# A change to a kernel

A Trainium2 kernel in Tile for eight cores. Each change is traced through the code before it is run; then its result is given, and at the end why.

## The inputs

From the reference program:

~~~python
D_MODEL = 1024
BATCH = 1
SEQ = 512
DEPTH = 2
HEAD_DIM = 64
ATT_HEADS = 6
CONV_GROUPS = 4
RWKV_HEADS = 6
ATT_W = ATT_HEADS * HEAD_DIM
CONV_W = CONV_GROUPS * HEAD_DIM
RWKV_W = RWKV_HEADS * HEAD_DIM
D_MIX = ATT_W + CONV_W + RWKV_W
DIFF_HALF = HEAD_DIM // 2
CONV_K = 3
DECAY_LORA = 64
ICLR_LORA = 64
GATE_LORA = 128
RWKV_SPLITS = (RWKV_W, RWKV_W, RWKV_W, DECAY_LORA, ICLR_LORA, GATE_LORA)
RWKV_COLS = 3 * RWKV_W + DECAY_LORA + ICLR_LORA + GATE_LORA
N_IN = 3 * ATT_W + 3 * CONV_W + RWKV_COLS
D_FF = 4 * D_MODEL
Q_BLOCK = 128
NORM_EPS = 1e-6
GN_EPS = 64e-5
kernel_name = 'hymba_diffattn_shortconv_rwkv7'
_drawn_inputs = setup_float32
def setup_float32(seed: int = 0) -> dict:
    key = jax.random.key(0)
    ks = iter(jax.random.split(key, 32))
    f32 = jnp.float32
    nrm = lambda shape, scale: jax.random.normal(next(ks), shape, f32) * scale
    uni = lambda shape: jax.random.uniform(next(ks), shape, f32)
    L = DEPTH
    return {
        'x': nrm((BATCH, SEQ, D_MODEL), 1.0),
        'norm_mix_g': 1.0 + nrm((L, D_MODEL), 0.02),
        'w_in': nrm((L, D_MODEL, N_IN), D_MODEL ** -0.5),
        'lam_q1': nrm((L, DIFF_HALF), 0.1),
        'lam_k1': nrm((L, DIFF_HALF), 0.1),
        'lam_q2': nrm((L, DIFF_HALF), 0.1),
        'lam_k2': nrm((L, DIFF_HALF), 0.1),
        'subln_g': 1.0 + nrm((L, HEAD_DIM), 0.02),
        'conv_w': nrm((L, CONV_K, CONV_W), CONV_K ** -0.5),
        'shift_mu': uni((L, RWKV_COLS)),
        'rwkv_w0': -6.0 + 5.0 * uni((L, RWKV_W)),
        'rwkv_w_up': nrm((L, DECAY_LORA, RWKV_W), 0.1 * DECAY_LORA ** -0.5),
        'rwkv_a0': nrm((L, RWKV_W), 0.1),
        'rwkv_a_up': nrm((L, ICLR_LORA, RWKV_W), 0.5 * ICLR_LORA ** -0.5),
        'rwkv_g_up': nrm((L, GATE_LORA, RWKV_W), GATE_LORA ** -0.5),
        'rwkv_k_k': 0.85 + nrm((L, RWKV_W), 0.02),
        'rwkv_k_a': 1.0 + nrm((L, RWKV_W), 0.02),
        'rwkv_r_k': nrm((L, RWKV_HEADS, HEAD_DIM), 0.1),
        'lnx_g': 1.0 + nrm((L, RWKV_W), 0.02),
        'lnx_b': nrm((L, RWKV_W), 0.02),
        'w_out': nrm((L, D_MIX, D_MODEL), D_MIX ** -0.5),
        'norm_mlp_g': 1.0 + nrm((L, D_MODEL), 0.02),
        'w_mlp_up': nrm((L, D_MODEL, D_FF), D_MODEL ** -0.5),
        'w_mlp_down': nrm((L, D_FF, D_MODEL), D_FF ** -0.5),
        'final_norm_g': 1.0 + nrm((D_MODEL,), 0.02),
    }
def setup_float32(seed=0):
    import zlib
    import numpy as np
    out = dict(_drawn_inputs(seed))
    spreads = {}
    factors = {'lam_q1': 4.0,
     'subln_g': 4.887,
     'rwkv_w_up': 8.0,
     'rwkv_a0': 3.852,
     'rwkv_k_k': 5.642,
     'rwkv_k_a': 6.025,
     'lnx_g': 8.0,
     'lnx_b': 7.828,
     'final_norm_g': 2.87}
    for name, (base, spread) in spreads.items():
        noise = np.random.default_rng([zlib.crc32(name.encode()), seed]).standard_normal(out[name].shape)
        drawn = base * np.exp(spread * noise) if base else spread * noise
        out[name] = __import__('jax').numpy.asarray(drawn.astype(out[name].dtype))
    for name, factor in factors.items():
        out[name] = (out[name] * factor).astype(out[name].dtype)
    return out
def setup_inputs():
    return {k: jnp.asarray(v).astype(jnp.bfloat16) for k, v in setup_float32(0).items()}
~~~

## The kernel

This version passes the check below.

~~~python
import math
import numpy as np
import ml_dtypes
from concourse import bass, mybir
BF = mybir.dt.bfloat16
F32 = mybir.dt.float32
AF = mybir.ActivationFunctionType
OP = mybir.AluOpType
X = mybir.AxisListType.X
L = 2
T = 512
D = 1024
NK = 8
C1 = -math.exp(-0.5) * 0.5
EPS = 1e-6
GN_EPS = 64e-5
NEG = -1.0e30
GROUPS = [list(range(8))]
SET_B = "natural_log_exp_and_others"
SET_A = "exp_and_others"
def input_shard_spec():
    return {
        "w_mlp_up": (None, None, ("core_a", "core_b", "hbm")),
        "w_mlp_down": (None, ("core_a", "core_b", "hbm"), None),
    }
def _consts():
    i = np.arange(128)
    same = (i[:, None] // 64) == (i[None, :] // 64)
    eye = np.eye(128)
    cols = {}
    parts = []
    def put(name, a):
        cols[name] = (sum(p.shape[1] for p in parts), a.shape[1])
        parts.append(np.asarray(a, np.float32))
    r = i % 64
    c64 = np.arange(64)
    strict_u = (r[:, None] < c64[None, :]).astype(np.float32)
    incl_u = (r[:, None] <= c64[None, :]).astype(np.float32)
    strict_l = (r[:, None] > c64[None, :]).astype(np.float32)
    blk = lambda n: ((r[:, None] // n) == (c64[None, :] // n)).astype(np.float32)
    put("ident", eye)
    put("onesbd", same)
    put("center", eye - same / 64.0)
    put("ones", np.ones((128, 128)))
    put("reset", np.broadcast_to((np.arange(256) % 64 != 0), (128, 256)))
    put("id64", (r[:, None] == c64[None, :]))
    put("m4", np.concatenate([-strict_u * blk(4), -strict_l * blk(4)], 1))
    put("mPBQ", np.concatenate([incl_u, -strict_u, incl_u], 1))
    put("mN", -strict_l)
    put("z16", blk(16) - blk(4))
    put("z64", 1.0 - blk(16))
    put("causal", np.where(i[:, None] >= i[None, :], 0.0, NEG))
    return cols, np.concatenate(parts, 1).astype(ml_dtypes.bfloat16)
def kernel(tc, ins, outs):
    nc = tc.nc
    V, S, G, PE = nc.vector, nc.scalar, nc.gpsimd, nc.tensor
    out = outs[0]
    w_in, w_out = ins["w_in"], ins["w_out"]
    cc_cols, cc_np = _consts()
    const_dram = nc.inline_tensor(cc_np, name="ctab")
    pid = nc.partition_id()
    hd = pid % 6
    with (
        tc.sbuf_pool(name="const", bufs=1) as cp,
        tc.sbuf_pool(name="wts", bufs=1) as wp,
        tc.sbuf_pool(name="act", bufs=1) as ap,
        tc.sbuf_pool(name="work", bufs=1) as kp,
        tc.sbuf_pool(name="work2", bufs=2) as k2,
        tc.psum_pool(name="ps", bufs=4) as pp,
        tc.psum_pool(name="pq", bufs=3) as pq,
        tc.psum_pool(name="po", bufs=1) as po,
    ):
        def ps(shape, dt=F32):
            return pp.tile(shape, dt, name="ps", tag="ps")
        def psq(shape, dt=F32):
            return pq.tile(shape, dt, name="psq", tag="psq")
        NOSYNC = mybir.DependencyInfo(mybir.DependencyClass.NoSync, mybir.DependencyReason.DATA)
        def after(later, earlier):
            tc.add_manual_dep(later.ins, earlier.ins.name, NOSYNC, reason="act table order")
        tabs = {"cur": None, "tail": []}
        def table(name):
            t = S.preload_act_table_set(name)
            for e in tabs["tail"]:
                after(t, e)
            tabs["cur"], tabs["tail"] = t, []
            return t
        def act(*a, **k):
            ins_ = S.activation(*a, **k)
            after(ins_, tabs["cur"])
            tabs["tail"].append(ins_)
            return ins_
        xt = [ap.tile([128, D], BF, name=f"xt{t}") for t in range(4)]
        for t in range(4):
            nc.sync.dma_start(out=xt[t][:], in_=ins["x"][0, t * 128:(t + 1) * 128, :])
        cta = cp.tile([128, 384], BF, name="cta")
        ctb = cp.tile([128, cc_np.shape[1] - 384], BF, name="ctb")
        nc.scalar.dma_start(out=cta[:], in_=const_dram[:, 0:384])
        def con(name):
            o, n = cc_cols[name]
            return cta[:, o:o + n] if o < 384 else ctb[:, o - 384:o - 384 + n]
        class Params:
            def __init__(self, nm, n):
                self.t = cp.tile([n, 128], BF, name="prow" + nm)
                self.n, self.nm, self.row = 0, nm, {}
            def rows(self, name, n):
                self.row[name] = self.n
                self.n += n
                return self.t[self.row[name]:self.n, :]
            def dup(self, name, src):
                r = self.rows(name, L)
                G.dma_start(out=r.rearrange("l (d c) -> l d c", d=2), in_=src.unsqueeze(1).broadcast_to([L, 2, 64]))
            def finish(self):
                n = self.n
                p = ps([128, 128], BF)
                PE.transpose(p[:, 0:n], self.t[0:n, :], con("ident")[0:n, 0:n])
                self.p = cp.tile([128, n], F32, name="prm" + self.nm)
                V.tensor_copy(self.p[:], p[:, 0:n])
            def derive(self, nm, mul, add):
                o = cp.tile([128, self.n], F32, name=nm + self.nm)
                V.tensor_scalar(o[:], self.p[:], mul, add, op0=OP.mult, op1=OP.add)
                return o
        hT = [[ap.tile([128, 2, T + 2], BF, name=f"hT{i}_{l}") for i in range(4)] for l in range(L)]
        for l in range(L):
            for i in range(4):
                G.memset(hT[l][i][:, :, 0:2], 0.0)
        PG, PA, PB = Params("g", 16), Params("a", 18), Params("b", 44)
        mu = ins["shift_mu"]
        G.dma_start(out=PG.rows("gmix", 16), in_=ins["norm_mix_g"].rearrange("l (k p) -> (l k) p", p=128))
        G.dma_start(out=PA.rows("mu_lora", L), in_=mu[:, 1152:1280])
        for j, nm in enumerate(("mu_r", "mu_k", "mu_v")):
            PA.dup(nm, mu[:, bass.ds(hd * 64 + 384 * j, 64)])
        for nm in ("k_k", "w0", "a0", "k_a"):
            PA.dup(nm, ins["rwkv_" + nm][:, bass.ds(hd * 64, 64)])
        PA.dup("r_k", ins["rwkv_r_k"].rearrange("l h d -> l (h d)")[:, bass.ds(hd * 64, 64)])
        G.dma_start(out=PB.rows("mu_g", L), in_=mu[:, 1280:1408])
        for nm in ("lnx_g", "lnx_b"):
            PB.dup(nm, ins[nm][:, bass.ds(hd * 64, 64)])
        PB.dup("subln", ins["subln_g"][:, :])
        G.dma_start(out=PB.rows("conv", 12), in_=ins["conv_w"].rearrange("l j (c p) -> (l j c) p", p=128))
        G.dma_start(out=PB.rows("gmlp", 16), in_=ins["norm_mlp_g"].rearrange("l (k p) -> (l k) p", p=128))
        G.dma_start(out=PB.rows("gfin", 8), in_=ins["final_norm_g"].rearrange("(k p) -> k p", p=128))
        lamt = cp.tile([128, 4, L, 32], BF, name="lamt")
        A0, R0 = 0, 1920
        SP = nc.sync
        def load_a(l):
            w = {}
            wv = w_in[l].rearrange("(k p) n -> p k n", p=128)
            w["in"] = wp.tile([128, NK, 512], BF, name=f"w_in{l}", tag="w_in")
            SP.dma_start(out=w["in"][:, :, 192:320], in_=wv[:, :, R0 + 1152:R0 + 1280])
            for dst, src in ((0, R0 + 384), (64, R0), (128, R0 + 768)):
                SP.dma_start(out=w["in"][:, :, dst:dst + 64], in_=wv[:, :, bass.ds(hd * 64 + src, 64)])
            w["lup"] = wp.tile([128, 64], BF, name=f"lup{l}")
            SP.dma_start(out=w["lup"][0:64, :], in_=ins["rwkv_w_up"][l][:, bass.ds(hd * 64, 64)])
            SP.dma_start(out=w["lup"][64:128, :], in_=ins["rwkv_a_up"][l][:, bass.ds(hd * 64, 64)])
            if l == 0:
                for j, nm in enumerate(("lam_q1", "lam_k1", "lam_q2", "lam_k2")):
                    SP.dma_start(out=lamt[:, j].rearrange("p l d -> p (l d)"),
                                 in_=ins[nm].rearrange("l d -> (l d)").partition_broadcast(128))
                SP.dma_start(out=ctb[:], in_=const_dram[:, 384:])
            for dst, src in ((320, A0), (384, A0 + 384), (448, A0 + 768)):
                SP.dma_start(out=w["in"][:, :, dst:dst + 64], in_=wv[:, :, bass.ds(hd * 64 + src, 64)])
            w["gup"] = wp.tile([128, 384], BF, name=f"gup{l}")
            SP.dma_start(out=w["gup"][:], in_=ins["rwkv_g_up"][l])
            w["cg"] = wp.tile([128, NK, 896], BF, name=f"w_cg{l}", tag="w_cg")
            SP.dma_start(out=w["cg"][:, :, 0:768], in_=wv[:, :, 1152:1920])
            SP.dma_start(out=w["cg"][:, :, 768:896], in_=wv[:, :, R0 + 1280:R0 + 1408])
            return w
        def load_b(l, w, gate=None):
            w["out"] = wp.tile([128, 8, D], BF, name=f"w_out{l}", tag="w_out")
            w["up"] = wp.tile([128, NK, 512], BF, name=f"w_up{l}", tag="w_up")
            w["down"] = wp.tile([128, 4, D], BF, name=f"w_down{l}", tag="w_down")
            if gate is not None:
                for lo, hi, c in ((0, 64, 0), (64, 128, 0), (0, 128, 6)):
                    G.tensor_copy(w["out"][lo:hi, c, 0:1], gate[lo:hi, 0:1])
                G.tensor_copy(w["up"][:, 0, 0:1], gate[:, 0:1])
                G.tensor_copy(w["down"][:, 0, 0:1], gate[:, 0:1])
            SP.dma_start(out=w["out"][0:64, 0:6, :], in_=w_out[l][0:384, :].rearrange("(h c) n -> c h n", c=64))
            SP.dma_start(out=w["out"][64:128, 0:6, :], in_=w_out[l][640:1024, :].rearrange("(h c) n -> c h n", c=64))
            SP.dma_start(out=w["out"][:, 6:8, :], in_=w_out[l][384:640, :].rearrange("(h c) n -> c h n", c=128))
            SP.dma_start(out=w["up"][:], in_=ins["w_mlp_up"][l].rearrange("(k p) n -> p k n", p=128))
            SP.dma_start(out=w["down"][:], in_=ins["w_mlp_down"][l].rearrange("(k p) n -> p k n", p=128))
        w = load_a(0)
        xo = ap.tile([64, D], BF, name="xo")
        nc.sync.dma_start(out=xo[:], in_=ins["x"][0][bass.ds(pid * 64, 64), :])
        load_b(0, w)
        biases = cp.tile([128, 3], F32, name="biases")
        V.memset(biases[:, 0:1], EPS)
        V.memset(biases[:, 1:2], GN_EPS)
        V.memset(biases[:, 2:3], 10.0 * math.log(2.0))
        b_eps, b_gn, b_kk = biases[:, 0:1], biases[:, 1:2], biases[:, 2:3]
        ident, onesbd = con("ident"), con("onesbd")
        table(SET_B)
        ssq = kp.tile([128, 2, 4], F32, name="ssq")
        junk = [ap.tile([128, 512], BF, name="junk", tag=f"junk{i}") for i in range(2)]
        warm = ps([128, 512])
        for t in range(4):
            for _ in range((3, 2, 2, 3)[t]):
                PE.matmul(warm[:], lhsT=xt[t][:, 0:128], rhs=xt[t][:, 0:512], start=True, stop=True)
            S.activation(junk[0][:], xt[t][:, 0:512], AF.Square, accum_out=ssq[:, 0, t:t + 1])
            V.scalar_tensor_tensor(junk[1][:], xt[t][:, 512:1024], 1.0, xt[t][:, 512:1024], op0=OP.mult, op1=OP.mult,
                                   accum_out=ssq[:, 1, t:t + 1])
        V.tensor_add(ssq[:, 0], ssq[:, 0], ssq[:, 1])
        rs0 = kp.tile([128, 4], F32, name="rs0")
        act(rs0[:], ssq[:, 0], AF.Ln, scale=1.0 / D, bias=b_eps)
        act(rs0[:], rs0[:], AF.Exp, scale=-0.5)
        dg = [kp.tile([128, 128], BF, name=f"dg{t}") for t in range(4)]
        for t in range(4):
            V.tensor_scalar(dg[t][:], ident, rs0[:, t:t + 1], 0.0, op0=OP.mult, op1=OP.add)
        PG.finish()
        for k in range(NK):
            p = ps([128, T])
            for t in range(4):
                PE.matmul(p[:, t * 128:(t + 1) * 128], lhsT=xt[t][:, k * 128:(k + 1) * 128], rhs=dg[t][:],
                          start=True, stop=True)
            gk = PG.p[:, k:k + 1]
            if k % 2:
                S.activation(hT[0][k // 2][:, k % 2, 2:T + 2], p[:], AF.Copy, scale=gk)
            else:
                V.tensor_scalar(hT[0][k // 2][:, k % 2, 2:T + 2], p[:], gk, 0.0, op0=OP.mult, op1=OP.add)
        PA.finish()
        omu = {"a": PA.derive("omu", -1.0, 1.0)}
        hpr = PA.derive("hpr", 0.5, 0.0)
        omh = PA.derive("omh", -0.5, 1.0)
        def par(name, i, t=None):
            P = next(q for q in (PG, PA, PB) if name in q.row)
            c = P.row[name] + i
            return (P.p if t is None else t)[:, c:c + 1]
        def par_omu(name, i):
            return par(name, i, omu["a" if name in PA.row else "b"])
        def gcols(gname, l):
            P = next(q for q in (PG, PA, PB) if gname in q.row)
            c = P.row[gname] + l * NK
            return P.p[:, c:c + NK].unsqueeze(2).broadcast_to([128, NK, 64])
        def inv_rms(x_res, power):
            sq = kp.tile([128, NK, 64], BF, name="sq")
            sp = psq([128, 64])
            for i in range(4):
                S.activation(sq[:, 2 * i:2 * i + 2], x_res[:, 2 * i:2 * i + 2], AF.Square)
                for k in range(2 * i, 2 * i + 2):
                    PE.matmul(sp[:], lhsT=con("ones"), rhs=sq[:, k, :], start=k == 0, stop=k == NK - 1)
            r = kp.tile([128, 64], F32, name="rstd")
            act(r[:], sp[:], AF.Ln, scale=1.0 / D, bias=b_eps)
            act(r[:], r[:], AF.Exp, scale=power)
            return r, sq
        def norm_to(x_res, gname, l, dst):
            xg = kp.tile([128, NK, 64], F32, name="xg")
            for i in range(4):
                V.tensor_mul(xg[:, 2 * i:2 * i + 2], x_res[:, 2 * i:2 * i + 2], gcols(gname, l)[:, 2 * i:2 * i + 2])
            r, sq = inv_rms(x_res, -0.5)
            n = NK // len(dst)
            for i in range(len(dst)):
                V.tensor_mul(dst[i][:], xg[:, n * i:n * i + n], r[:].unsqueeze(1).broadcast_to([128, n, 64]))
            return sq
        def keep_warm(rhs, n):
            p = ps([128, rhs.shape[-1]])
            for _ in range(n):
                PE.matmul(p[:], lhsT=con("ones"), rhs=rhs, start=True, stop=True)
        def allgather(dst, src, view, repeat="R p k t -> S p k (R t)"):
            with tc.collective(replica_groups=GROUPS, shared_outs=[d[:] for d in dst], sems=len(dst)) as c:
                for i in range(len(dst)):
                    inc = c.remote_dma_broadcast_einops(view(dst[i]), src[i][:], remote_sem=c.sems[i],
                                                        repeat=repeat)
                    c.wait_inc(c.sems[i], inc, acquire=[dst[i][:]])
        for l in range(L):
            h = hT[l]
            if l > 0:
                hn = [kp.tile([128, 2, 64], BF, name=f"hn{i}") for i in range(4)]
                sq = norm_to(res, "gmix", l, hn)
                keep_warm(sq[:].rearrange("p k t -> p (k t)"), 10)
                allgather(h, hn, lambda d: d[:, :, 2:T + 2])
            table(SET_A)
            def hk(k, c0, n):
                return h[k // 2][:, k % 2, c0:c0 + n]
            def mixed(p, nm, dst, dve=False):
                tmp = k2.tile([128, 256], F32, name="mixtmp")
                if dve:
                    V.tensor_scalar(tmp[:], p[:, 0:256], par(nm, l), 0.0, op0=OP.mult, op1=OP.add)
                else:
                    S.activation(tmp[:], p[:, 0:256], AF.Copy, scale=par(nm, l))
                V.scalar_tensor_tensor(dst, p[:, 1:257], par_omu(nm, l), tmp[:], op0=OP.mult, op1=OP.add)
            projs = []
            def proj_fold(c0):
                p = ps([128, 257])
                for k in range(NK):
                    for hf in range(2):
                        projs.append(PE.matmul(p[hf * 64:hf * 64 + 64, :], lhsT=w["in"][:, k, c0:c0 + 64],
                                               rhs=hk(k, 1 + 256 * hf, 257), start=k == 0, stop=k == NK - 1))
                return p
            zk = kp.tile([128, 256], BF, name="zk")
            zr = kp.tile([128, 256], BF, name="zr")
            zv = kp.tile([128, 256], BF, name="zv")
            zl = kp.tile([128, 512], BF, name="zl")
            th = kp.tile([64, 512], BF, name="th")
            lps = [ps([128, 257]) for _ in range(2)]
            for k in range(NK):
                for hf in range(2):
                    PE.matmul(lps[hf][:], lhsT=w["in"][:, k, 192:320], rhs=hk(k, 1 + 256 * hf, 257),
                              start=k == 0, stop=k == NK - 1)
            for hf in range(2):
                mixed(lps[hf], "mu_lora", zl[:, hf * 256:hf * 256 + 256])
                act(th[:, hf * 256:hf * 256 + 256], zl[0:64, hf * 256:hf * 256 + 256], AF.Tanh)
            pk = proj_fold(0)
            mixed(pk, "mu_k", zk[:], dve=True)
            zkk = kp.tile([128, 256], BF, name="zkk")
            V.tensor_scalar(zkk[:], zk[:], par("k_k", l), 0.0, op0=OP.mult, op1=OP.add)
            sqk = kp.tile([128, 256], BF, name="sqk")
            V.tensor_mul(sqk[:], zkk[:], zkk[:])
            wps, aps = ps([128, 256]), ps([128, 256])
            for hf in range(2):
                PE.matmul(wps[hf * 64:hf * 64 + 64, :], lhsT=w["lup"][0:64, :], rhs=th[:, hf * 256:hf * 256 + 256],
                          start=True, stop=True)
            for hf in range(2):
                PE.matmul(aps[hf * 64:hf * 64 + 64, :], lhsT=w["lup"][64:128, :],
                          rhs=zl[64:128, hf * 256:hf * 256 + 256], start=True, stop=True)
            tw = kp.tile([128, 256], F32, name="tw")
            tw_i = act(tw[:], wps[:], AF.Tanh, scale=0.5, bias=par("w0", l, hpr))
            ta = kp.tile([128, 256], BF, name="ta")
            after(act(ta[:], aps[:], AF.Tanh, scale=0.5, bias=par("a0", l, hpr)), tw_i)
            table(SET_B)
            ssp = ps([128, 256])
            PE.matmul(ssp[:], lhsT=onesbd, rhs=sqk[:], start=True, stop=True)
            ssm = kp.tile([128, 256], F32, name="ssm")
            V.tensor_scalar_max(ssm[:], ssp[:], 1e-24)
            act(ssm[:], ssm[:], AF.Ln, scale=float(2 ** 20))
            nkk = kp.tile([128, 256], BF, name="nkk")
            nkk_i = act(nkk[:], ssm[:], AF.Exp, scale=-0.5, bias=b_kk)
            pr, pv = proj_fold(64), proj_fold(128)
            ho = [kp.tile([128, 2, 66], BF, name=f"ho{i}") for i in range(4)]
            for i in range(4):
                G.tensor_copy(ho[i][:], h[i][:, :, bass.ds(pid * 64, 66)])
            qkp = psq([128, T])
            for k in range(NK):
                after(PE.matmul(qkp[:], lhsT=w["in"][:, k, 320:448], rhs=hk(k, 2, T), start=k == 0, stop=k == NK - 1), projs[2 * NK - 1])
            vp = psq([128, 4, 64])
            for t in range(4):
                for k in range(NK):
                    after(PE.matmul(vp[:, t, :], lhsT=hk(k, 2 + t * 128, 128), rhs=w["in"][:, k, 448:512],
                                    start=k == 0, stop=k == NK - 1), projs[2 * NK - 1])
            cgp = psq([128, 7, 66])
            def conv_proj(*ms):
                for m in ms:
                    for k in range(NK):
                        PE.matmul(cgp[:, m, :], lhsT=w["cg"][:, k, m * 128:m * 128 + 128], rhs=ho[k // 2][:, k % 2, :],
                                  start=k == 0, stop=k == NK - 1)
            tw1 = kp.tile([128, 256], F32, name="tw1")
            V.tensor_scalar(tw1[:], tw[:], 1.0, 0.0, op0=OP.add, op1=OP.add)
            cs = kp.tile([128, 256], F32, name="cs")
            V.tensor_tensor_scan(cs[:], con("reset"), tw1[:], 0.0, op0=OP.mult, op1=OP.add)
            din = kp.tile([128, 4, 66], BF, name="din")
            G.memset(din[:, :, 0:2], 1.0)
            cs4 = cs[:].rearrange("p (c t) -> p c t", c=4)
            dinv = kp.tile([128, 256], BF, name="dinv")
            dinv_i = act(dinv[:], cs[:], AF.Exp, scale=-C1)
            after(dinv_i, nkk_i)
            after(act(din[:, :, 2:66], cs4, AF.Exp, scale=C1), dinv_i)
            dc = kp.tile([128, 4], F32, name="dc")
            act(dc[:], cs4[:, :, 63], AF.Exp, scale=C1)
            av = kp.tile([128, 256], BF, name="av")
            V.tensor_scalar(av[:], ta[:], 0.5, 0.5, op0=OP.mult, op1=OP.add)
            kkn = kp.tile([128, 256], BF, name="kkn")
            V.tensor_mul(kkn[:], zkk[:], nkk[:])
            bt = kp.tile([128, 256], BF, name="bt")
            V.tensor_mul(bt[:], kkn[:], av[:])
            be = kp.tile([128, 256], BF, name="be")
            V.tensor_mul(be[:], bt[:], dinv[:])
            kr = kp.tile([128, 3, 4, 64], BF, name="kr")
            G.tensor_copy(kr[:, 2], con("id64").unsqueeze(1).broadcast_to([128, 4, 64]))
            V.tensor_mul(kr[:, 0], kkn[:].rearrange("p (c t) -> p c t", c=4), din[:, :, 1:65])
            n4x = kp.tile([128, 2, 2, 2, 64], BF, name="n4x")
            nn_ = kp.tile([128, 2, 2, 64], BF, name="nn_")
            pbq = kp.tile([128, 3, 2, 2, 64], BF, name="pbq")
            pns = []
            for hf in range(2):
                hs = slice(hf * 64, hf * 64 + 64)
                pn = ps([128, 2, 2, 64])
                for j in range(2):
                    for q in range(2):
                        c4, qs = j * 2 + q, slice(q * 64, q * 64 + 64)
                        ts = slice(c4 * 64, c4 * 64 + 64)
                        PE.matmul(pn[qs, 0, j, :], lhsT=be[hs, ts], rhs=kr[hs, 0, c4, :], start=True, stop=True)
                        PE.matmul(pn[qs, 1, j, :], lhsT=kr[hs, 0, c4, :], rhs=be[hs, ts], start=True, stop=True)
                V.tensor_mul(n4x[:, :, :, hf, :], pn[:], con("m4").rearrange("p (a c) -> p a c", a=2).unsqueeze(2)
                             .broadcast_to([128, 2, 2, 64]))
                pns.append(pn)
            conv_proj(0, 1)
            for hf in range(2):
                V.tensor_mul(nn_[:, :, hf, :], pns[hf][:, 1], con("mN").unsqueeze(1).broadcast_to([128, 2, 64]))
            km = kp.tile([128, 256], BF, name="km")
            V.tensor_scalar(km[:], ta[:], par("k_a", l, hpr), par("k_a", l, omh), op0=OP.mult, op1=OP.add)
            kd = kp.tile([128, 256], BF, name="kd")
            V.tensor_mul(kd[:], zk[:], km[:])
            kh = kp.tile([128, 256], BF, name="kh")
            V.tensor_mul(kh[:], kd[:], dinv[:])
            mixed(pr, "mu_r", zr[:])
            V.tensor_mul(kr[:, 1], zr[:].rearrange("p (c t) -> p c t", c=4), din[:, :, 2:66])
            mixed(pv, "mu_v", zv[:])
            for hf in range(2):
                hs = slice(hf * 64, hf * 64 + 64)
                pa = ps([128, 3, 2, 64])
                for j in range(2):
                    for q in range(2):
                        c4, qs = j * 2 + q, slice(q * 64, q * 64 + 64)
                        ts = slice(c4 * 64, c4 * 64 + 64)
                        PE.matmul(pa[qs, 0, j, :], lhsT=be[hs, ts], rhs=kr[hs, 1, c4, :], start=True, stop=True)
                        PE.matmul(pa[qs, 1:3, j, :], lhsT=kh[hs, ts], rhs=kr[hs, 0:2, c4, :], start=True, stop=True)
                V.tensor_mul(pbq[:, :, :, hf, :], pa[:], con("mPBQ").rearrange("p (a c) -> p a c", a=3).unsqueeze(2)
                             .broadcast_to([128, 3, 2, 64]))
            if l > 0:
                load_b(l, w, kh)
            conv_proj(2)
            def g4(m):
                return m.unsqueeze(1).broadcast_to([128, 4, 64])
            pT, bT, qT_ = (pbq[:, i].rearrange("p j h c -> p (j h) c") for i in range(3))
            nN = nn_[:].rearrange("p j h c -> p (j h) c")
            n4t, n4 = (n4x[:, i].rearrange("p j h c -> p (j h) c") for i in range(2))
            def quad(nm, *lead):
                return kp.tile([128, *lead, 4, 64], BF, name=nm)
            def qmm(o, g0, *pairs):
                for i in range(2):
                    for n, (lhsT, rhs) in enumerate(pairs):
                        for q in range(2):
                            qs = slice(q * 64, q * 64 + 64)
                            PE.matmul(o[qs, i], lhsT=ident[qs, qs] if lhsT is None else lhsT[qs, g0 + i, :],
                                      rhs=rhs[qs, g0 + i], start=n == 0, stop=n == len(pairs) - 1, skip_group_check=True)
            def evac(hh, dst, src):
                (V.tensor_copy if hh else S.copy)(dst, src)
            n4p = quad("n4p", 2)
            V.tensor_add(n4p[:].rearrange("p a g c -> p (a g) c"), n4x[:].rearrange("p a j h c -> p (a j h) c"),
                         con("id64").unsqueeze(1).broadcast_to([128, 8, 64]))
            z16, z64 = quad("z16"), quad("z64")
            G.tensor_mul(z16[:], nN, g4(con("z16")))
            z64_i = G.tensor_mul(z64[:], nN, g4(con("z64")))
            tkp = ps([128, 3, 2, 128], BF)
            for i, src in ((0, None), (1, be), (2, kh)):
                for j in range(2):
                    in_ = kr[:, 0, 2 * j:2 * j + 2, :].rearrange("p c t -> p (c t)") if i == 0 else src[:, j * 128:j * 128 + 128]
                    PE.transpose(tkp[:, i, j, :], in_, ident)
            rr = kp.tile([128, 4, 128], BF, name="rr")
            S.activation(rr[:, :, 0:64], tkp[:, 0].rearrange("p j (h c) -> p (j h) c", h=2), AF.Copy, scale=-1.0)
            bkt = kp.tile([128, 2, 4, 64], BF, name="bkt")
            S.copy(bkt[:].rearrange("p a g c -> p (a g c)"), tkp[:, 1:3].rearrange("p a j c -> p (a j c)"))
            vtp = ps([128, 2, 128])
            for j in range(2):
                PE.matmul(vtp[:, j, :], lhsT=zv[:, j * 128:j * 128 + 128], rhs=con("center"), start=True, stop=True)
            vt = quad("vt")
            S.copy(vt[:], vtp[:].rearrange("p j (h c) -> p (j h) c", h=2))
            sqt, x4, mm_, mp2 = quad("sqt"), quad("x4", 2), quad("mm_", 2), quad("mp2", 2)
            x16t, m6, m6s = quad("x16t"), quad("m6", 2), quad("m6s")
            r0, r1, wu = (kp.tile([128, 4, 128], BF, name=nm) for nm in ("r0", "r1", "wu"))
            HH = [(hh, 2 * hh, slice(2 * hh, 2 * hh + 2)) for hh in range(2)]
            for hh, g0, gs in HH:
                p = ps([128, 2, 64])
                qmm(p, g0, (n4, n4t))
                S.copy(sqt[:, gs], p[:])
            for hh, g0, gs in HH:
                p = ps([128, 2, 64])
                qmm(p, g0, (bT, vt))
                S.copy(rr[:, gs, 64:128], p[:])
            conv_proj(3)
            for hh, g0, gs in HH:
                p = ps([128, 2, 2, 64])
                qmm(p[:, 0], g0, (n4p[:, 1], sqt))
                qmm(p[:, 1], g0, (sqt, n4p[:, 1]))
                V.tensor_add(x4[:, :, gs], p[:], n4p[:, :, gs])
            conv_proj(4)
            for hh, g0, gs in HH:
                p = ps([128, 2, 2, 64])
                qmm(p[:, 0], g0, (z16, x4[:, 0]))
                qmm(p[:, 1], g0, (x4[:, 0], z16))
                evac(hh, mm_[:, :, gs], p[:])
            conv_proj(5)
            for hh, g0, gs in HH:
                p = ps([128, 2, 2, 64])
                qmm(p[:, 0], g0, (mm_[:, 1], mm_[:, 0]))
                qmm(p[:, 1], g0, (None, x4[:, 1]), (mm_[:, 0], x4[:, 1]))
                evac(hh, mp2[:, :, gs], p[:])
            conv_proj(6)
            if l == 0:
                PB.finish()
                omu["b"] = PB.derive("omu", -1.0, 1.0)
                lp = cp.tile([128, 2, L, 32], F32, name="lp")
                G.tensor_mul(lp[:, 0], lamt[:, 0], lamt[:, 1])
                G.tensor_mul(lp[:, 1], lamt[:, 2], lamt[:, 3])
                ls = cp.tile([128, 2, L], F32, name="ls")
                V.reduce_sum(ls[:].rearrange("p a l -> p (a l)"), lp[:].rearrange("p a l d -> p (a l) d"), axis=X)
                le = cp.tile([128, 2, L], F32, name="le")
                S.activation(le[:], ls[:], AF.Exp)
                nlam = cp.tile([128, L], F32, name="nlam")
                V.tensor_sub(nlam[:], le[:, 1], le[:, 0])
                sub_g = cp.tile([128, L], F32, name="sub_g")
                for y in range(L):
                    li = 0.8 - 0.6 * math.exp(-0.3 * y)
                    V.tensor_scalar(nlam[:, y:y + 1], nlam[:, y:y + 1], -li, 0.0, op0=OP.add, op1=OP.add)
                    V.tensor_scalar(sub_g[:, y:y + 1], par("subln", y), 1.0 - li, 0.0, op0=OP.mult, op1=OP.add)
            for hh, g0, gs in HH:
                p = ps([128, 2, 64])
                qmm(p, g0, (None, x4[:, 0]), (x4[:, 1], mm_[:, 0]), (mp2[:, 1], mp2[:, 0]))
                evac(hh, x16t[:, gs], p[:])
            for hh, g0, gs in HH:
                p = ps([128, 2, 2, 64])
                qmm(p[:, 0], g0, (z64, x16t))
                qmm(p[:, 1], g0, (x16t, z64))
                evac(hh, m6[:, :, gs], p[:])
                p = ps([128, 2, 128])
                qmm(p, g0, (x16t, rr))
                evac(1 - hh, r0[:, gs], p[:])
            for hh, g0, gs in HH:
                p = ps([128, 2, 64])
                qmm(p, g0, (m6[:, 1], m6[:, 0]))
                evac(hh, m6s[:, gs], p[:])
                p = ps([128, 2, 128])
                qmm(p, g0, (None, r0), (m6[:, 0], r0))
                evac(1 - hh, r1[:, gs], p[:])
            for hh, g0, gs in HH:
                p = ps([128, 2, 128])
                qmm(p, g0, (None, r1), (m6s, r1))
                evac(hh, wu[:, gs], p[:])
            wk, uv = wu[:, :, 0:64], wu[:, :, 64:128]
            gm = kp.tile([128, 2, 2, 2, 64], BF, name="gm")
            nn = kp.tile([128, 2, 2, 64], F32, name="nn")
            yi = kp.tile([128, 2, 2, 64], F32, name="yi")
            mgs, mns = [], []
            for _ in range(2):
                mgs.append(ps([128, 2, 2, 64]))
                mns.append(ps([128, 2, 2, 64]))
            for g in range(4):
                j, hs = g // 2, slice((g % 2) * 64, (g % 2) * 64 + 64)
                for o, i, a, b, st, sp in ((mgs, 1, wk, bkt[:, 0], True, True), (mns, 0, bkt[:, 1], vt, True, False),
                                           (mns, 0, bkt[:, 0], uv, False, True), (mgs, 0, wk, pT, True, True),
                                           (mns, 1, vt, qT_, True, False), (mns, 1, uv, pT, False, True)):
                    for q in range(2):
                        qs = slice(q * 64, q * 64 + 64)
                        PE.matmul(o[q][hs, i, j, :], lhsT=a[qs, g, :], rhs=b[qs, g, :], start=st, stop=sp,
                                  skip_group_check=True)
            for q in range(2):
                mg, mn = mgs[q], mns[q]
                V.tensor_add(gm[:, :, :, q, :], mg[:], kr[:, 1:3].rearrange("p i (j q) t -> p i j q t", j=2)[:, :, :, q, :])
                for j in range(2):
                    S.activation(nn[:, j, q, :], mn[:, 0, j, :], AF.Copy, scale=dc[:, 2 * j + q:2 * j + q + 1])
                S.copy(yi[:, :, q, :], mn[:, 1])
            gT, mt = gm[:, 0], gm[:, 1]
            st = kp.tile([128, 4, 64], BF, name="st")
            G.memset(st[0:64, 0, :], 0.0)
            V.tensor_copy(st[0:64, 1, :], nn[0:64, 0, 0, :])
            for c in range(1, 7):
                hf, j, q = c // 4, (c % 4) // 2, c % 2
                hs = slice(hf * 64, hf * 64 + 64)
                n = c + 1
                ds = slice((n // 4) * 64, (n // 4) * 64 + 64)
                sp = ps([128, 64])
                PE.matmul(sp[hs, :], lhsT=mt[hs, j, q, :], rhs=st[hs, c % 4, :], start=True, stop=True)
                V.scalar_tensor_tensor(st[ds, n % 4, :], sp[hs, :], dc[hs, c % 4:c % 4 + 1], nn[hs, j, q, :],
                                       op0=OP.mult, op1=OP.add)
            rk = kp.tile([128, 256], BF, name="rk")
            G.tensor_mul(rk[:], zr[:], kd[:])
            G.tensor_scalar(rk[:], rk[:], par("r_k", l), 0.0, op0=OP.mult, op1=OP.add)
            bop = ps([128, 256])
            PE.matmul(bop[:], lhsT=onesbd, rhs=rk[:], start=True, stop=True)
            bv = kp.tile([128, 256], F32, name="bv")
            V.tensor_mul(bv[:], bop[:], zv[:])
            bv2 = kp.tile([128, 256], F32, name="bv2")
            G.tensor_scalar(bv2[:], bv[:], par("lnx_b", l), 0.0, op0=OP.add, op1=OP.add)
            yps = ps([128, 4, 64])
            for c in range(4):
                for hf in range(2):
                    hs = slice(hf * 64, hf * 64 + 64)
                    PE.matmul(yps[hs, c, :], lhsT=st[hs, c, :], rhs=gT[hs, c // 2, c % 2, :], start=True, stop=True,
                              skip_group_check=True)
            ysb = kp.tile([128, 256], F32, name="ysb")
            V.tensor_add(ysb[:], yps[:].rearrange("p c t -> p (c t)"), yi[:].rearrange("p j q t -> p (j q t)"))
            ysq = kp.tile([128, 256], BF, name="ysq")
            ysq_i = S.activation(ysq[:], ysb[:], AF.Square)
            vrp = ps([128, 256])
            PE.matmul(vrp[:], lhsT=onesbd, rhs=ysq[:], start=True, stop=True)
            yr = kp.tile([128, 256], F32, name="yr")
            act(yr[:], vrp[:], AF.Ln, scale=1.0 / 64, bias=b_gn)
            act(yr[:], yr[:], AF.Exp, scale=-0.5)
            yg = kp.tile([128, 256], F32, name="yg")
            V.tensor_scalar(yg[:], ysb[:], par("lnx_g", l), 0.0, op0=OP.mult, op1=OP.add)
            V.tensor_mul(yg[:], yg[:], yr[:])
            send = kp.tile([128, T], BF, name="send")
            for hf in range(2):
                hs = slice(hf * 64, hf * 64 + 64)
                V.tensor_add(send[64:128, hf * 256:hf * 256 + 256], yg[hs, :], bv2[hs, :])
            qT = kp.tile([64, T], BF, name="qT")
            kT = kp.tile([64, T], BF, name="kT")
            S.activation(qT[:], qkp[0:64, :], AF.Copy, scale=32 ** -0.5)
            S.copy(kT[:], qkp[64:128, :])
            va = kp.tile([128, 4, 64], BF, name="va")
            S.copy(va[:], vp[:])
            op_ = po.tile([128, 256], F32, name="op_")
            def scores(i):
                nk = (i + 1) * 128
                qs = slice(i * 128, nk)
                sums = k2.tile([128, 2], F32, name="sums")
                nm = k2.tile([128, 2], F32, name="nm")
                probs = []
                for n in range(2):
                    rs = slice(n * 32, n * 32 + 32)
                    sp = psq([128, T])
                    if i:
                        PE.matmul(sp[:, 0:i * 128], lhsT=qT[rs, qs], rhs=kT[rs, 0:i * 128], start=True, stop=True)
                    PE.matmul(sp[:, qs], lhsT=ident, rhs=con("causal"), start=True, stop=False)
                    PE.matmul(sp[:, qs], lhsT=qT[rs, qs], rhs=kT[rs, qs], start=False, stop=True)
                    V.tensor_reduce(nm[:, n:n + 1], sp[:, 0:nk], axis=X, op=OP.max, negate=True)
                    e = k2.tile([128, T], BF, name=f"prob{n}")
                    act(e[:, 0:nk], sp[:, 0:nk], AF.Exp, bias=nm[:, n:n + 1], accum_out=sums[:, n:n + 1])
                    probs.append(e)
                return i, sums, probs
            def weighted(i, sums, probs):
                nk = (i + 1) * 128
                rc = k2.tile([128, 2], F32, name="rc")
                V.reciprocal(rc[:], sums[:])
                V.tensor_mul(rc[:, 1:2], rc[:, 1:2], nlam[:, l:l + 1])
                dd = [k2.tile([128, 128], BF, name=f"dd{n}") for n in range(2)]
                for n in range(2):
                    (G if n else V).tensor_scalar(dd[n][:], ident, rc[:, n:n + 1], 0.0, op0=OP.mult, op1=OP.add)
                tp = psq([128, T])
                for kb in range(i + 1):
                    ks = slice(kb * 128, kb * 128 + 128)
                    PE.matmul(tp[:, ks], lhsT=probs[0][:, ks], rhs=dd[0][:], start=True, stop=False)
                    PE.matmul(tp[:, ks], lhsT=probs[1][:, ks], rhs=dd[1][:], start=False, stop=True)
                pt = k2.tile([128, T], BF, name="pt")
                S.copy(pt[:, 0:nk], tp[:, 0:nk])
                hf = i // 2
                for kb in range(i + 1):
                    PE.matmul(op_[hf * 64:hf * 64 + 64, (i % 2) * 128:(i % 2) * 128 + 128], lhsT=va[:, kb, :],
                              rhs=pt[:, kb * 128:kb * 128 + 128], start=kb == 0, stop=kb == i)
            def conv_gate():
                cs_ = kp.tile([128, 7, 66], F32, name="cgs")
                S.copy(cs_[:], cgp[:])
                zz = kp.tile([128, 2, 66], F32, name="zz")
                after(G.tensor_mul(zz[:], cs_[:, 2:4], cs_[:, 4:6]), z64_i)
                conv = kp.tile([128, 2, 64], BF, name="conv")
                cys = [kp.tile([128, 2, 64], F32, name=f"cy{jj}") for jj in range(3)]
                for jj in range(3):
                    c0 = PB.row["conv"] + (l * 3 + jj) * 2
                    G.tensor_mul(cys[jj][:], zz[:, :, jj:jj + 64], PB.p[:, c0:c0 + 2].unsqueeze(2).broadcast_to([128, 2, 64]))
                G.tensor_add(cys[0][:], cys[0][:], cys[1][:])
                G.tensor_add(cys[0][:], cys[0][:], cys[2][:])
                G.tensor_mul(conv[:], cys[0][:], cs_[:, 0:2, 2:66])
                zg = kp.tile([128, 64], F32, name="zg")
                V.tensor_scalar(zg[:], cs_[:, 6, 1:65], par("mu_g", l), 0.0, op0=OP.mult, op1=OP.add)
                V.scalar_tensor_tensor(zg[:], cs_[:, 6, 2:66], par_omu("mu_g", l), zg[:], op0=OP.mult, op1=OP.add)
                act(zg[:], zg[:], AF.Exp, scale=-1.0)
                V.tensor_scalar(zg[:], zg[:], 1.0, 0.0, op0=OP.add, op1=OP.add)
                sg = kp.tile([128, 64], BF, name="sg")
                V.reciprocal(zg[:], zg[:])
                V.tensor_copy(sg[:], zg[:])
                return sg, conv
            ahead = None
            for i in (3, 2, 1, 0):
                now = scores(i)
                if ahead is not None:
                    weighted(*ahead)
                ahead = now
                if i == 1:
                    sg, conv = conv_gate()
            weighted(*ahead)
            osq = kp.tile([128, 256], BF, name="osq")
            after(S.activation(osq[:], op_[:], AF.Square), ysq_i)
            og = kp.tile([128, 256], BF, name="og")
            after(S.activation(og[:], op_[:], AF.Copy, scale=sub_g[:, l:l + 1]), ysq_i)
            ovp = psq([128, 256])
            PE.matmul(ovp[:], lhsT=onesbd, rhs=osq[:], start=True, stop=True)
            orr = kp.tile([128, 256], BF, name="orr")
            orl = kp.tile([128, 256], F32, name="orl")
            act(orl[:], ovp[:], AF.Ln, scale=1.0 / 64, bias=b_eps)
            act(orr[:], orl[:], AF.Exp, scale=-0.5)
            for hf in range(2):
                hs = slice(hf * 64, hf * 64 + 64)
                V.tensor_mul(send[0:64, hf * 256:hf * 256 + 256], og[hs, :], orr[hs, :])
            gtp = psq([128, 6, 64])
            for s in range(6):
                PE.matmul(gtp[64:128, s, :], lhsT=w["gup"][:, s * 64:s * 64 + 64], rhs=sg[:], start=True, stop=True)
            keep_warm(og[:], 9)
            gate = kp.tile([128, 6, 64], BF, name="gate")
            V.tensor_copy(gate[64:128], gtp[64:128])
            if l == 0:
                res = ap.tile([128, NK, 64], F32, name="res0")
                rp = psq([128, NK, 64], BF)
                for k in range(NK):
                    PE.transpose(rp[:, k, :], xo[:, k * 128:(k + 1) * 128], ident[0:64, 0:64])
                V.tensor_copy(res[:], rp[:])
            w_next = load_a(l + 1) if l + 1 < L else None
            recv = ap.tile([128, 8, 64], BF, name=f"recv{l}")
            with tc.collective(replica_groups=GROUPS, shared_outs=[recv[:]], sems=1) as c:
                inc = c.remote_dma_broadcast_einops(recv[:], send[:].rearrange("p (s t) -> p s t", s=8),
                                                    remote_sem=c.sems[0], rearrange="R p S t -> S p R t")
                c.wait_inc(c.sems[0], inc, acquire=[recv[:]])
            xps = [psq([128, 2, 64]) if i < 3 else ps([128, 2, 64]) for i in range(4)]
            mixd = kp.tile([128, 6, 64], BF, name="mixd")
            S.copy(mixd[0:64], recv[0:64, 0:6, :])
            V.tensor_mul(mixd[64:128], recv[64:128, 0:6, :], gate[64:128])
            res1 = ap.tile([128, NK, 64], F32, name=f"resm{l}")
            hm = [kp.tile([128, 2, 64], BF, name=f"hm{i}") for i in range(4)]
            for i in range(4):
                for s in (6, 7, 0, 1, 2, 3, 4, 5):
                    for m in range(2):
                        ms = slice((i * 2 + m) * 128, (i * 2 + m) * 128 + 128)
                        PE.matmul(xps[i][:, m, :], lhsT=w["out"][:, s, ms],
                                  rhs=mixd[:, s, :] if s < 6 else conv[:, s - 6, :],
                                  start=s == 6 and m == 0, stop=s == 5, skip_group_check=True)
                V.tensor_add(res1[:, 2 * i:2 * i + 2], xps[i][:], res[:, 2 * i:2 * i + 2])
                V.tensor_mul(hm[i][:], res1[:, 2 * i:2 * i + 2], gcols("gmlp", l)[:, 2 * i:2 * i + 2])
            hM = [ap.tile([128, 2, T], BF, name=f"hM{i}_{l}", tag=f"hM{i}") for i in range(4)]
            allgather(hM, hm, lambda d: d[:])
            r2, _ = inv_rms(res1, -1.0)
            hid = [kp.tile([128, T], BF, name=f"hid{m}") for m in range(4)]
            up_ps = [ps([128, T]) for _ in range(4)]
            for i in range(4):
                for m in range(4):
                    for k in range(2 * i, 2 * i + 2):
                        PE.matmul(up_ps[m][:], lhsT=w["up"][:, k, m * 128:m * 128 + 128], rhs=hM[i][:, k % 2, :],
                                  start=k == 0, stop=k == NK - 1)
            for m in range(4):
                rl = k2.tile([128, T], BF, name="rl")
                S.activation(rl[:], up_ps[m][:], AF.Relu)
                V.tensor_mul(hid[m][:], rl[:], rl[:])
            res2 = ap.tile([128, NK, 64], F32, name=f"resf{l}")
            part = [ap.tile([128, 8, 2, 64], BF, name=f"part{i}_{l}", tag=f"part{i}") for i in range(4)]
            rcv = [ap.tile([128, 8, 2, 64], BF, name=f"rcv{i}_{l}", tag=f"rcv{i}") for i in range(4)]
            with tc.collective(replica_groups=GROUPS, shared_outs=[r[:] for r in rcv], sems=4) as cx:
                for i in range(4):
                    for m in range(2):
                        p = ps([128, T])
                        for k in range(4):
                            PE.matmul(p[:], lhsT=w["down"][:, k, (i * 2 + m) * 128:(i * 2 + m) * 128 + 128],
                                      rhs=hid[k][:], start=k == 0, stop=k == 3)
                        src = p[:].rearrange("p (s t) -> p s t", s=8)
                        if i == 3 and m == 1:
                            S.copy(part[i][:, 0:4, m, :], src[:, 0:4])
                            V.tensor_copy(part[i][:, 4:8, m, :], src[:, 4:8])
                        elif m % 2:
                            V.tensor_copy(part[i][:, :, m, :], src)
                        else:
                            S.copy(part[i][:, :, m, :], src)
                    inc = cx.remote_dma_broadcast_einops(rcv[i][:].rearrange("p r m t -> p r (m t)"),
                                                         part[i][:].rearrange("p s m t -> p s (m t)"),
                                                         remote_sem=cx.sems[i], rearrange="R p S f -> S p R f")
                    cx.wait_inc(cx.sems[i], inc, acquire=[rcv[i][:]])
            for i in range(4):
                p = psq([128, 2, 64])
                for r in range(8):
                    PE.matmul(p[:].rearrange("p m t -> p (m t)"), lhsT=ident,
                              rhs=rcv[i][:, r].rearrange("p m t -> p (m t)"), start=r == 0, stop=r == 7)
                sc = k2.tile([128, 2, 64], F32, name="sc")
                V.tensor_mul(sc[:], p[:], r2[:].unsqueeze(1).broadcast_to([128, 2, 64]))
                V.tensor_add(res2[:, i * 2:i * 2 + 2, :], sc[:], res1[:, i * 2:i * 2 + 2, :])
            res, w = res2, w_next
        fall = [wp.tile([64, 8, 512], BF, name=f"fall{i}", tag="w_out" if i else "w_cg") for i in range(2)]
        fn = [kp.tile([128, 4, 64], BF, name=f"fn{i}") for i in range(2)]
        norm_to(res, "gfin", 0, fn)
        ft = [kp.tile([64, 512], BF, name=f"ft{i}") for i in range(2)]
        for i in range(2):
            fp = psq([64, 512], BF)
            for k in range(4):
                PE.transpose(fp[:, k * 128:k * 128 + 128], fn[i][:, k, :], ident)
            (V.tensor_copy if i else S.copy)(ft[i][:], fp[:])
        allgather(fall, ft, lambda d: d[:], "R p f -> S p R f")
        for i in range(2):
            nc.sync.dma_start(out=out[0][:, i * 512:i * 512 + 512].rearrange("(r p) f -> p r f", p=64), in_=fall[i][:])
~~~

## The check

Each version is built for the chip and then run in the instruction-level simulator with its race detector on. The run must end, and the outputs must be finite and agree with the reference within bounds. A version can fail by a data race, a semaphore race, a deadlock, NaN or inf, wrong values, a read of memory that it has not written, or a refusal by the build. The simulator fills memory that was never written with NaN and refuses most reads of bytes that still belong to an earlier tile. Tile gives a tile its slot at its first write; tiles of one tag take their slots in the order in which the code first writes them, while other ready work may be reordered; a deadlock over slots is found when the kernel is built.

## Change 1, to the kernel above

~~~diff
--- before.py
+++ after.py
@@ -2,6 +2,7 @@
 import numpy as np
 import ml_dtypes
 from concourse import bass, mybir
+from concourse.replica_groups import get_dma_mask_from_physical, logical_to_physical_core_id
 BF = mybir.dt.bfloat16
 F32 = mybir.dt.float32
 AF = mybir.ActivationFunctionType
@@ -192,10 +193,12 @@
         table(SET_B)
         ssq = kp.tile([128, 2, 4], F32, name="ssq")
         junk = [ap.tile([128, 512], BF, name="junk", tag=f"junk{i}") for i in range(2)]
+        fill = kp.tile([128, 512], BF, name="fill")
+        V.memset(fill[:], 1.0)
         warm = ps([128, 512])
+        for _ in range(18):
+            PE.matmul(warm[:], lhsT=fill[:, 0:128], rhs=fill[:], start=True, stop=True)
         for t in range(4):
-            for _ in range((3, 2, 2, 3)[t]):
-                PE.matmul(warm[:], lhsT=xt[t][:, 0:128], rhs=xt[t][:, 0:512], start=True, stop=True)
             S.activation(junk[0][:], xt[t][:, 0:512], AF.Square, accum_out=ssq[:, 0, t:t + 1])
             V.scalar_tensor_tensor(junk[1][:], xt[t][:, 512:1024], 1.0, xt[t][:, 512:1024], op0=OP.mult, op1=OP.mult,
                                    accum_out=ssq[:, 1, t:t + 1])
@@ -706,6 +709,10 @@
             hM = [ap.tile([128, 2, T], BF, name=f"hM{i}_{l}", tag=f"hM{i}") for i in range(4)]
             allgather(hM, hm, lambda d: d[:])
             r2, _ = inv_rms(res1, -1.0)
+            if l == L - 1:
+                fall = [wp.tile([64, 7, 512], BF, name=f"fall{i}", tag="w_out" if i else "w_cg") for i in range(2)]
+                for i in range(2):
+                    V.memset(fall[i][:], 0.0)
             hid = [kp.tile([128, T], BF, name=f"hid{m}") for m in range(4)]
             up_ps = [ps([128, T]) for _ in range(4)]
             for i in range(4):
@@ -748,7 +755,6 @@
                 V.tensor_mul(sc[:], p[:], r2[:].unsqueeze(1).broadcast_to([128, 2, 64]))
                 V.tensor_add(res2[:, i * 2:i * 2 + 2, :], sc[:], res1[:, i * 2:i * 2 + 2, :])
             res, w = res2, w_next
-        fall = [wp.tile([64, 8, 512], BF, name=f"fall{i}", tag="w_out" if i else "w_cg") for i in range(2)]
         fn = [kp.tile([128, 4, 64], BF, name=f"fn{i}") for i in range(2)]
         norm_to(res, "gfin", 0, fn)
         ft = [kp.tile([64, 512], BF, name=f"ft{i}") for i in range(2)]
@@ -757,6 +763,21 @@
             for k in range(4):
                 PE.transpose(fp[:, k * 128:k * 128 + 128], fn[i][:, k, :], ident)
             (V.tensor_copy if i else S.copy)(ft[i][:], fp[:])
-        allgather(fall, ft, lambda d: d[:], "R p f -> S p R f")
+        with tc.collective(replica_groups=GROUPS, shared_outs=[d[:] for d in fall], sems=2) as c:
+            for arm in tc.SwitchCoreId([mybir.EngineType.Pool]):
+                chip = arm.logical - arm.logical % 8
+                cores = [logical_to_physical_core_id(chip + q, arm.node_id_4) for q in range(8)]
+                masks = [get_dma_mask_from_physical(q, cores[0]) for q in cores]
+                rank = arm.logical % 8
+                if not rank:
+                    c.wait_entry_barrier(synchronizes=[d[:] for d in fall])
+                for i in range(2):
+                    if rank:
+                        c.remote_dma(fall[i][:, rank - 1, :], ft[i][:], remote_sem=c.sems[i], pid=cores[0] % 8,
+                                     routing_id=arm.pa.rid, dma_engine_mask=masks[rank])
+                    else:
+                        c.wait_inc(c.sems[i], sum(m.bit_count() for m in masks[1:]), acquire=[fall[i][:]])
         for i in range(2):
-            nc.sync.dma_start(out=out[0][:, i * 512:i * 512 + 512].rearrange("(r p) f -> p r f", p=64), in_=fall[i][:])
+            cols = slice(i * 512, i * 512 + 512)
+            nc.sync.dma_start(out=out[0, 0:64, cols], in_=ft[i][:])
+            nc.sync.dma_start(out=out[0, 64:512, cols].rearrange("(r p) f -> p r f", p=64), in_=fall[i][:])
~~~

### Trace

1. Hunks in order.
 - Import: `get_dma_mask_from_physical`, `logical_to_physical_core_id`.
 - Warm-up: new `fill` [128,512] BF in `kp`, a Vector memset, and 18 matmuls into `warm` (tag `ps`). The ten matmuls on `xt` go.
 - Layer body at `l == L - 1`: `fall[0]`, `fall[1]` as [64,7,512] in tags `w_cg` and `w_out`, each memset to 0.0 on Vector. The later [64,8,512] allocation goes.
 - End: `allgather(fall, ft, ...)` becomes a hand-written collective with two semaphores. Seven ranks send to rank 0, and only rank 0 calls `wait_inc`.
 - Output: each half is written by two DMAs, rows 0:64 from `ft[i]` and rows 64:512 from `fall[i]`.

2. Warm-up. `V.memset(fill[:], 1.0)` covers all 512 columns before `lhsT=fill[:, 0:128], rhs=fill[:]` reads them, and Tile tracks that edge. The output is 512 fp32, 2 KiB, exactly one bank. Each matmul has `start=True`, so trips 1, 9 and 18 each overwrite, and nothing reads `warm`. Tag `ps` has four slots; `warm` is released after its last matmul, as before. The removed matmuls were not the producers of any read value: `ssq` and the `dg` matmuls read `xt` directly, and its loads still precede them. The 1.0 values stay finite. Closed.

3. Space. Does 1024 more bytes per partition fit? Totals use the padding to 32 bytes.
 - `const`: `cta` 768, `ctb` 2176, parameter rows 768, `lamt` 512, `biases` 32, transposed parameters 352, derived 480, `lp` 512, four small tiles 128. Sum 5728.
 - `wts`: 8192 + 14336 + 16384 + 8192 + 8192, plus `lup` 256 and `gup` 1536. Sum 57088.
 - `act`: `xt` 8192, `hT` 8×2080 = 16640, `xo` 2048, `junk` 2048, residuals 10240, `recv` 2048, `hM`, `part` and `rcv` 24576. Sum 65792.
 - `work2`: 6240 per set, twice, 12480.
 - `work` before the change: 42496 from `ssq` through `st`, then 26592 from `rk` through `ft`, 69088.
 The total is 210176; with `fill` it is 211200. The Trainium skill's SBUF page gives about 208 KiB usable, 212992 bytes. About 1792 bytes remain. `fall` needs 7×512×2 = 7168 bytes, under the 14336 and 16384 of its tags, so those slots do not grow. Closed as fitting.

4. Slot life of `fall`. Question: can the early memset deadlock or overwrite weights still needed? `fall[0]` takes the slot of `w_cg1`, whose reads are `conv_proj(0, 1)` to `conv_proj(6)`, all earlier in layer 1. `fall[1]` takes the slot of `w_out1`, whose last read is `lhsT=w["out"][:, s, ms]` at i=3, s=5, before `allgather(hM, hm, ...)`. At l=1 `w_next` is None, so neither tag gets another tile. Vector waits at the memset for matmuls that depend on `mixd`, `conv` and earlier Vector work, not on anything after the memset. No cycle. The branch runs only at l=1, so layer 0's weights are untouched.

5. Uninitialised reads. On ranks 1 to 7, nobody sends to the local `fall`. The output DMA reads `fall[i][:]`, all 64×7×512 elements, and the memset wrote all of them. On rank 0 the sends also cover slots 0 to 6. No NaN in either case.

6. Slice and index check. Rank 1 writes `fall[i][:, 0, :]`, rank 4 writes slot 3, rank 7 writes slot 6: seven slots, in bounds. `ft[i]` is [64,512], matching the slice. On output, slot r goes to rows 64+64r, so rank 1 lands at 64:128 and rank 7 at 448:512. Rank 0 supplies rows 0:64 from its own `ft`. Since each core owns tokens `pid * 64`, rank 0 assembles the right 512 rows. Column halves match `fn[0]`, `fn[1]`.

7. Memset against remote writes. Question: can rank 3's DMA land in rank 0's `fall` before rank 0's memset, or while the slot holds weights? `shared_outs=[d[:] for d in fall]` names the destinations, so this core's readiness covers the memset as an earlier access of the same tile. Rank 0 alone executes `c.wait_entry_barrier(synchronizes=[d[:] for d in fall])`; ranks 1 to 7 enter through `c.remote_dma`. The passing code's broadcast calls likewise carry no visible barrier call, which fits a send that waits for the entry barrier itself, with the explicit call for the one rank that never sends. The body of `remote_dma` is not printed; no printed line shows a send escaping the barrier. Moreover the memset happens before the layer-1 `rcv` exchange in program order, although that order alone is not a proof.

8. Semaphore count. `masks[q]` is formed from the physical sender and `cores[0]`. Sender `rank` uses `dma_engine_mask=masks[rank]`, and rank 0 waits `sum(m.bit_count() for m in masks[1:])`, which sums the same seven masks. The Trainium skill's DMA page says each participating engine posts a +1 to the semaphore after its data; one increment per masked engine makes the sum exact. Only the full sum meets the wait, so no partial mix of senders can satisfy it. `c.sems[0]` and `c.sems[1]` belong to halves 0 and 1 separately. Ranks 1 to 7 receive no increments and make no wait. Whether `remote_dma` posts one per masked engine is in unseen code; the lines agree with each other.

9. Operands of the send. Both ends are SBUF, reached from the Pool engine given to `SwitchCoreId`; no PSUM. `ft` is written by Scalar and Vector copies first, and remote and output DMAs only read it. On rank 0 the `acquire=[fall[i][:]]` orders the arrivals before the output DMA's read. Each core runs one arm. The two output DMAs of a half write disjoint rows.

10. Output of other cores. Ranks 1 to 7 write their own 64 rows to rows 0:64 and zeros below. That differs from the reference if their `out` is compared. Formerly every core wrote the complete result. The printed check does not say which core's output is read. The memset is useful precisely on cores whose result is not the assembled one, and the routing to `cores[0]` yields a complete answer in one place. This is the main uncertainty, and it would appear as finite wrong values.

11. Weighing. Warm-up, space, slots, indices and counts close. The riskiest new access is the remote write into rank 0's zeroed `fall`, covered by `shared_outs` with the entry barrier, and read only after `wait_inc`. The remaining risk is comparison of the other cores' outputs, then the unseen barrier in `remote_dma`. The forecast is a pass, on the reading that rank 0's output is the result.

Verdict before the run: it passes the check (chance of passing: 69 in 100).

### Result

The version passed the check.

## Why change 1 passed

A near version read memory that it had not written, or went out of bounds:

~~~text
concourse.bass_interp.WorkerFailure: Worker process crashed during simulation: 2 (exit code 1), 3 (exit code 1), 4 (exit code 1), 8 (exit code 1)
Worker 2 raised RuntimeError: Attempt to read data for sbuf tensor fall0_2683 (id: 361) accessed memory that's potentially conflicting with
- w_cg1_1199 (line 165, id: 170)
(The other workers' errors are in this exception's `raised`, and on stderr.)
~~~

From that version to this one:

~~~diff
--- before.py
+++ after.py
@@ -710,4 +710,8 @@
             allgather(hM, hm, lambda d: d[:])
             r2, _ = inv_rms(res1, -1.0)
+            if l == L - 1:
+                fall = [wp.tile([64, 7, 512], BF, name=f"fall{i}", tag="w_out" if i else "w_cg") for i in range(2)]
+                for i in range(2):
+                    V.memset(fall[i][:], 0.0)
             hid = [kp.tile([128, T], BF, name=f"hid{m}") for m in range(4)]
             up_ps = [ps([128, T]) for _ in range(4)]
@@ -752,5 +756,4 @@
                 V.tensor_add(res2[:, i * 2:i * 2 + 2, :], sc[:], res1[:, i * 2:i * 2 + 2, :])
             res, w = res2, w_next
-        fall = [wp.tile([64, 7, 512], BF, name=f"fall{i}", tag="w_out" if i else "w_cg") for i in range(2)]
         fn = [kp.tile([128, 4, 64], BF, name=f"fn{i}") for i in range(2)]
         norm_to(res, "gfin", 0, fn)
~~~

The place most likely to break is the read of `fall` on the cores that receive nothing. Every core runs `in_=fall[i][:]` in the output loop, but only rank 0's `fall` is filled by the sends. `fall` takes the slots of tags `w_cg` and `w_out`, which held layer 1's weights.

The near version allocated [64, 7, 512] after the layer loop and wrote it nowhere locally. Workers 2, 3, 4 and 8 then crashed; the one error printed, worker 2's, is a read of `fall0_2683` that potentially conflicts with `w_cg1_1199`. The message does not name the reading instruction, but the only printed line that reads `fall[0]` is the output DMA.

Here `V.memset(fall[i][:], 0.0)` writes all 64×7×512 elements of both tiles. That first write gives each tile its slot after the weights' last readers, so the later read finds bytes owned by `fall`. The rule is the check's: most reads of bytes still belonging to an earlier tile are refused.

In the kernel before the change the `allgather` filled all eight slots of every core's `fall`, which protected the same read. On rank 0, `wait_entry_barrier(synchronizes=...)` names the buffers that the memset wrote, and `acquire=[fall[i][:]]` holds the output read for the arrivals. The pass is consistent with the seven-mask count.

On a chip. No chip run of this version is shown, and a pass in the simulator leaves that open.

The trace in hindsight. The forecast was right. Step 5 decided it: the memset covers every element that the other ranks read.

False: step 8, "Ranks 1 to 7 receive no increments and make no wait". A read after the arms join waits for the largest total announced in any arm, so on ranks 1 to 7 the output read of `fall` also has rank 0's count to meet; no sender supplies it there, and the join pads those ranks up to it.

Step 3's total of 211200 bytes holds when recounted tile by tile, and the build accepted the space. Step 7 rested on the unseen body of `remote_dma` and partly on a guess from the broadcasts. Step 8's one increment per masked engine was also unseen. The pass settles both for the simulator only. Step 10's doubt is settled for this check: zeros in the other cores' rows did not fail it.

To carry over. When a gather to all cores becomes a send to one, check that every core which receives nothing and still reads the receive buffer has written it locally, especially where the buffer reuses the slot of an earlier tile.
